# Loads of the last small expert's down-projection units in the MoE tail, and the matching waits of the tensor engine

A Trainium2 kernel in raw Bass, reviewed for correctness before it was run.

## The reference

~~~python
import math
import jax, jax.numpy as jnp
from jax import lax
import numpy as np
D_MODEL = 1024
BATCH = 1
SEQ = 256
DEPTH = 2
CHUNK = 64
HEAD_DIM = 64
RWKV_HEADS = 8
SB_HEADS = 8
RWKV_W = RWKV_HEADS * HEAD_DIM
SB_W = SB_HEADS * HEAD_DIM
D_MIX = RWKV_W + SB_W
DECAY_RANK = 32
ICLR_RANK = 32
VRES_RANK = 32
GATE_RANK = 96
D_FF = 3584
N_EXPERTS = 8
TOP_K = 2
SB_BLOCK = 128
NORM_EPS = 1e-6
LNX_EPS = 64e-5
DECAY_SCALE = math.exp(-0.5)
kernel_name = 'hybrid_rwkv7_stickbreaking_moe_block'
def _rwkv_cols(has_vres):
    return 3 * RWKV_W + DECAY_RANK + ICLR_RANK + GATE_RANK + (VRES_RANK if has_vres else 0)
def _rmsnorm(x, g):
    xf = x.astype(jnp.float32)
    y = xf * lax.rsqrt(jnp.mean(xf * xf, axis=-1, keepdims=True) + NORM_EPS)
    return (y * g.astype(jnp.float32)).astype(x.dtype)
def _heads(t, n_heads):
    return t.reshape(t.shape[:-1] + (n_heads, t.shape[-1] // n_heads))
def _token_shift(p, mu):
    prev = jnp.pad(p, ((0, 0), (1, 0), (0, 0)))[:, :-1]
    return p + mu * (prev - p)
def _rwkv7_scan(r, w, k, v, z, b):
    def step(S, inp):
        r_t, w_t, k_t, v_t, z_t, b_t = inp
        Sz = jnp.einsum('bhvk,bhk->bhv', S, z_t)
        S = S * w_t[:, :, None, :] + Sz[..., None] * b_t[:, :, None, :] + v_t[..., None] * k_t[:, :, None, :]
        return S, jnp.einsum('bhvk,bhk->bhv', S, r_t)
    B, T, H, N = r.shape
    xs = (jnp.moveaxis(r, 1, 0), jnp.moveaxis(w, 1, 0), jnp.moveaxis(k, 1, 0),
          jnp.moveaxis(v, 1, 0), jnp.moveaxis(z, 1, 0), jnp.moveaxis(b, 1, 0))
    _, ys = lax.scan(step, jnp.zeros((B, H, N, N), jnp.float32), xs)
    return jnp.moveaxis(ys, 0, 1)
def _rwkv7_group(proj, p, v_first):
    f32 = jnp.float32
    has_vres = v_first is not None
    sizes = [RWKV_W] * 3 + [DECAY_RANK, ICLR_RANK, GATE_RANK] + ([VRES_RANK] if has_vres else [])
    parts = jnp.split(_token_shift(proj, p['mu']), [int(o) for o in np.cumsum(sizes)[:-1]], axis=-1)
    r, k, v, w_dn, a_dn, g_dn = parts[:6]
    decay = jnp.exp(-DECAY_SCALE * jax.nn.sigmoid((p['decay0'] + jnp.tanh(w_dn) @ p['decay_up']).astype(f32)))
    iclr = jax.nn.sigmoid((p['iclr0'] + a_dn @ p['iclr_up']).astype(f32))
    gate = (jax.nn.sigmoid(g_dn) @ p['gate_up']).astype(f32)
    if has_vres:
        v = v + (v_first - v) * jax.nn.sigmoid(p['vres0'] + parts[6] @ p['vres_up'])
    else:
        v_first = v
    r, k, v = r.astype(f32), k.astype(f32), v.astype(f32)
    kk = _heads(k * p['k_k'], RWKV_HEADS)
    kk = kk * lax.rsqrt(jnp.maximum(jnp.sum(kk * kk, axis=-1, keepdims=True), 1e-12))
    k = k * (1.0 + (iclr - 1.0) * p['k_a'])
    rh, kh, vh = _heads(r, RWKV_HEADS), _heads(k, RWKV_HEADS), _heads(v, RWKV_HEADS)
    wh, ah = _heads(decay, RWKV_HEADS), _heads(iclr, RWKV_HEADS)
    y = _rwkv7_scan(rh, wh, kh, vh, -kk, kk * ah)
    mean = jnp.mean(y, axis=-1, keepdims=True)
    var = jnp.mean(jnp.square(y - mean), axis=-1, keepdims=True)
    y = ((y - mean) * lax.rsqrt(var + LNX_EPS)).reshape(r.shape) * p['lnx_g'] + p['lnx_b']
    bonus = (jnp.sum(rh * kh * p['r_k'], axis=-1, keepdims=True) * vh).reshape(r.shape)
    return (y + bonus) * gate, v_first
def _stick_breaking(q, k, v):
    B, T, H, N = q.shape
    f32 = jnp.float32
    qh = jnp.transpose(q, (0, 2, 1, 3)).astype(f32) * (N ** -0.5)
    kh = jnp.transpose(k, (0, 2, 1, 3)).astype(f32)
    vh = jnp.transpose(v, (0, 2, 1, 3)).astype(f32)
    nb = T // SB_BLOCK
    q_blocks = jnp.transpose(qh.reshape(B, H, nb, SB_BLOCK, N), (2, 0, 1, 3, 4))
    kpos = jnp.arange(T)
    def block(args):
        qb, i = args
        qpos = i * SB_BLOCK + jnp.arange(SB_BLOCK)
        z = jnp.einsum('bhqd,bhkd->bhqk', qb, kh)
        mask = kpos[None, :] < qpos[:, None]
        log_keep = jnp.where(mask, jax.nn.log_sigmoid(-z), 0.0)
        between = lax.cumsum(log_keep, axis=3, reverse=True) - log_keep
        att = jnp.where(mask, jnp.exp(jax.nn.log_sigmoid(z) + between), 0.0)
        return jnp.einsum('bhqk,bhkd->bhqd', att, vh)
    o = lax.map(block, (q_blocks, jnp.arange(nb)))
    return jnp.transpose(o, (1, 0, 3, 2, 4)).reshape(B, T, H, N)
def _mixer(h, p, v_first):
    proj = h @ p['w_in']
    n_rwkv = p['mu'].shape[0]
    y_a, v_first = _rwkv7_group(proj[..., :n_rwkv], p, v_first)
    q, k, v = jnp.split(proj[..., n_rwkv:], 3, axis=-1)
    o = _stick_breaking(_heads(q, SB_HEADS), _heads(k, SB_HEADS), _heads(v, SB_HEADS))
    o = o * lax.rsqrt(jnp.mean(o * o, axis=-1, keepdims=True) + NORM_EPS)
    y_b = o.reshape(h.shape[:-1] + (SB_W,)) * p['sb_g']
    y = jnp.concatenate([y_a, y_b], axis=-1).astype(h.dtype) @ p['w_out']
    return y, v_first
def _swiglu(h, w_gate, w_up, w_down):
    return (jax.nn.silu(h @ w_gate) * (h @ w_up)) @ w_down
def _moe(h, router, w_gate, w_up, w_down):
    B, T, D = h.shape
    hf = h.reshape(B * T, D)
    logits = (hf @ router).astype(jnp.float32)
    top_v, top_i = lax.top_k(logits, TOP_K)
    gates = jax.nn.softmax(top_v, axis=-1)
    dense_gate = jnp.sum(jax.nn.one_hot(top_i, N_EXPERTS, dtype=jnp.float32) * gates[..., None], axis=1)
    dense_gate = dense_gate.astype(h.dtype)
    out = jnp.zeros_like(hf)
    for e in range(N_EXPERTS):
        out = out + dense_gate[:, e:e + 1] * _swiglu(hf, w_gate[e], w_up[e], w_down[e])
    return out.reshape(B, T, D)
def _gain(key, n):
    return 1.0 + 0.05 * jax.random.normal(key, (n,), jnp.float32)
def _normal(key, shape, scale):
    return scale * jax.random.normal(key, shape, jnp.float32)
def _init_layer(key, l):
    ks = jax.random.split(key, 24)
    has_vres = l > 0
    n_rwkv = _rwkv_cols(has_vres)
    s = '_' + str(l)
    p = {}
    p['mix_pre' + s] = _gain(ks[0], D_MODEL)
    p['w_in' + s] = _normal(ks[1], (D_MODEL, n_rwkv + 3 * SB_W), D_MODEL ** -0.5)
    p['mu' + s] = jax.random.uniform(ks[2], (n_rwkv,), jnp.float32)
    p['decay0' + s] = _normal(ks[3], (RWKV_W,), 1.0)
    p['decay_up' + s] = _normal(ks[4], (DECAY_RANK, RWKV_W), DECAY_RANK ** -0.5)
    p['iclr0' + s] = _normal(ks[5], (RWKV_W,), 0.5)
    p['iclr_up' + s] = _normal(ks[6], (ICLR_RANK, RWKV_W), ICLR_RANK ** -0.5)
    p['gate_up' + s] = _normal(ks[7], (GATE_RANK, RWKV_W), GATE_RANK ** -0.5)
    if has_vres:
        p['vres0' + s] = _normal(ks[8], (RWKV_W,), 0.5)
        p['vres_up' + s] = _normal(ks[9], (VRES_RANK, RWKV_W), VRES_RANK ** -0.5)
    p['k_k' + s] = 0.85 + _normal(ks[10], (RWKV_W,), 0.05)
    p['k_a' + s] = 1.0 + _normal(ks[11], (RWKV_W,), 0.05)
    p['r_k' + s] = _normal(ks[12], (RWKV_HEADS, HEAD_DIM), 0.1)
    p['lnx_g' + s] = _gain(ks[13], RWKV_W)
    p['lnx_b' + s] = _normal(ks[14], (RWKV_W,), 0.02)
    p['sb_g' + s] = _gain(ks[15], SB_W)
    p['w_out' + s] = _normal(ks[16], (D_MIX, D_MODEL), D_MIX ** -0.5)
    p['mix_post' + s] = _gain(ks[17], D_MODEL)
    p['ffn_pre' + s] = _gain(ks[18], D_MODEL)
    if l % 2 == 0:
        p['ff_gate' + s] = _normal(ks[19], (D_MODEL, D_FF), D_MODEL ** -0.5)
        p['ff_up' + s] = _normal(ks[20], (D_MODEL, D_FF), D_MODEL ** -0.5)
        p['ff_down' + s] = _normal(ks[21], (D_FF, D_MODEL), D_FF ** -0.5)
    else:
        p['router' + s] = _normal(ks[19], (D_MODEL, N_EXPERTS), D_MODEL ** -0.5)
        p['moe_gate' + s] = _normal(ks[20], (N_EXPERTS, D_MODEL, D_FF), D_MODEL ** -0.5)
        p['moe_up' + s] = _normal(ks[21], (N_EXPERTS, D_MODEL, D_FF), D_MODEL ** -0.5)
        p['moe_down' + s] = _normal(ks[22], (N_EXPERTS, D_FF, D_MODEL), D_FF ** -0.5)
    p['ffn_post' + s] = _gain(ks[23], D_MODEL)
    return p
def setup_inputs(seed: int = 0) -> dict:
    key = jax.random.key(seed)
    ks = jax.random.split(key, DEPTH + 1)
    params = {'x': jax.random.normal(ks[0], (BATCH, SEQ, D_MODEL), jnp.float32)}
    for l in range(DEPTH):
        params.update(_init_layer(ks[l + 1], l))
    return params
def reference(x,
              mix_pre_0, w_in_0, mu_0, decay0_0, decay_up_0, iclr0_0, iclr_up_0, gate_up_0,
              k_k_0, k_a_0, r_k_0, lnx_g_0, lnx_b_0, sb_g_0, w_out_0, mix_post_0,
              ffn_pre_0, ff_gate_0, ff_up_0, ff_down_0, ffn_post_0,
              mix_pre_1, w_in_1, mu_1, decay0_1, decay_up_1, iclr0_1, iclr_up_1, gate_up_1,
              vres0_1, vres_up_1,
              k_k_1, k_a_1, r_k_1, lnx_g_1, lnx_b_1, sb_g_1, w_out_1, mix_post_1,
              ffn_pre_1, router_1, moe_gate_1, moe_up_1, moe_down_1, ffn_post_1):
    layers = [
        dict(mix_pre=mix_pre_0, w_in=w_in_0, mu=mu_0, decay0=decay0_0, decay_up=decay_up_0,
             iclr0=iclr0_0, iclr_up=iclr_up_0, gate_up=gate_up_0, k_k=k_k_0, k_a=k_a_0,
             r_k=r_k_0, lnx_g=lnx_g_0, lnx_b=lnx_b_0, sb_g=sb_g_0, w_out=w_out_0,
             mix_post=mix_post_0, ffn_pre=ffn_pre_0, ffn=(ff_gate_0, ff_up_0, ff_down_0),
             ffn_post=ffn_post_0),
        dict(mix_pre=mix_pre_1, w_in=w_in_1, mu=mu_1, decay0=decay0_1, decay_up=decay_up_1,
             iclr0=iclr0_1, iclr_up=iclr_up_1, gate_up=gate_up_1, vres0=vres0_1, vres_up=vres_up_1,
             k_k=k_k_1, k_a=k_a_1, r_k=r_k_1, lnx_g=lnx_g_1, lnx_b=lnx_b_1, sb_g=sb_g_1,
             w_out=w_out_1, mix_post=mix_post_1, ffn_pre=ffn_pre_1,
             ffn=(router_1, moe_gate_1, moe_up_1, moe_down_1), ffn_post=ffn_post_1),
    ]
    v_first = None
    for l in range(DEPTH):
        p = layers[l]
        y, v_first = _mixer(_rmsnorm(x, p['mix_pre']), p, v_first)
        x = x + _rmsnorm(y, p['mix_post'])
        hn = _rmsnorm(x, p['ffn_pre'])
        f = _swiglu(hn, *p['ffn']) if l % 2 == 0 else _moe(hn, *p['ffn'])
        x = x + _rmsnorm(f, p['ffn_post'])
    return x
_drawn_inputs = setup_inputs
def setup_inputs(seed=0):
    import zlib
    import numpy as np
    out = dict(_drawn_inputs(seed))
    spreads = {}
    factors = {}
    for name, (base, spread) in spreads.items():
        noise = np.random.default_rng([zlib.crc32(name.encode()), seed]).standard_normal(out[name].shape)
        drawn = base * np.exp(spread * noise) if base else spread * noise
        out[name] = __import__('jax').numpy.asarray(drawn.astype(out[name].dtype))
    for name, factor in factors.items():
        out[name] = (out[name] * factor).astype(out[name].dtype)
    return out
~~~

## The kernel before

This version passed the check below.

Parts that the change does not touch are left out, as marked.

~~~python
import math
from contextlib import ExitStack
import numpy as np
import concourse.bass as bass
import concourse.mybir as mybir
F32, F32R, I32 = mybir.dt.float32, mybir.dt.float32r, mybir.dt.int32
ALU, ACT, AX = mybir.AluOpType, mybir.ActivationFunctionType, mybir.AxisListType
P = 128
TOK, D, F = 256, 1024, 3584
TT = TOK // P
KD = D // P
HD = 64
RW = 512
G = RW // P
NSB = 8
LO_WA, LO_G = 64, 96
RANK = 32
NE, BIG, SMALL, EXTRA = 8, 96, 64, 6
SEL = BIG + SMALL
COLS, SMALL_AT, LAST_AT = 24, 12, 24
MAX_PAIRS = NE // 2 + EXTRA
FB = 512
NB = F // FB
TG = 32
BIG_GROUPS, SMALL_GROUPS = BIG // TG, SMALL // TG
QF = F // 4
HALF = QF // 2
ROWS = F // 2 // P
SLOTS, STEPS, DOWNS = 8, 2 * KD, 8
UNITS = STEPS + DOWNS
FT = 256
NF = F // FT
NC = TOK // HD
HB = HD // 2
MID = HB - 1
LEVELS = 6
DECAY_SCALE = math.exp(-0.5)
NORM_EPS, LNX_EPS = 1e-6, 64e-5
MASKED = -1e30
EXP_LN_TABLE = 6
ROW = dict(mu=0, decay0=14, iclr0=18, vres0=22, k_k=26, k_a=30, r_k=34, lnx_g=38, lnx_b=42, sb_g=46,
           mix_pre=50, ffn_pre=58)
NROWS = 66
LAYER_INPUTS = ["mix_pre", "w_in", "mu", "decay0", "decay_up", "iclr0", "iclr_up", "gate_up", "k_k",
                "k_a", "r_k", "lnx_g", "lnx_b", "sb_g", "w_out", "mix_post", "ffn_pre"]
INPUTS = (["x"] + [n + "_0" for n in LAYER_INPUTS + ["ff_gate", "ff_up", "ff_down", "ffn_post"]]
          + [n + "_1" for n in LAYER_INPUTS + ["vres0", "vres_up", "router", "moe_gate", "moe_up",
                                               "moe_down", "ffn_post"]])
SIGNALS = """x_loaded params_loaded prepared cols_mm cols_ready coef_ready ups_zero ups_loaded
# ... lines 50 to 66 left out
class Stream:
    def __init__(self, s, part, token_tiles, slot0, credit):
        self.T, self.slot0, self.credit = token_tiles, slot0, credit
        self.gu_loaded = [s[part + "gu_loaded0"], s[part + "gu_loaded1"]]
        self.d_loaded = [s[part + "d_loaded0"], s[part + "d_loaded1"]]
        self.gu_hi = s[part + "gu_hi"]
        self.gu_lo = s[part + "gu_lo"]
        self.d_hi = s[part + "d_hi"]
        self.d_lo = s[part + "d_lo"]
        self.gu_mm = s[part + "gu_mm"]
        self.silu = s[part + "silu"]
        self.h_done = s[part + "h_done"]
        self.tr_mm = s[part + "tr_mm"]
        self.hT_hi = s[part + "hT_hi"]
        self.hT_lo = s[part + "hT_lo"]
        self.dn_mm = s[part + "dn_mm"]
def build(nc, a, out):
    with ExitStack() as ctx:
        s = {n: ctx.enter_context(nc.semaphore(n)) for n in SIGNALS}
        mw_loaded = [s[f"mw_loaded{i}"] for i in range(4)]
        bank = [ctx.enter_context(nc.psum_tensor(f"bank{i}", [P, 512], F32)) for i in range(8)]
# ... lines 88 to 110 left out
        at = top[0]
        hT_small, = place(at, ("hT_small", [2, ROWS, SMALL_GROUPS, TG], F32))
        vf, = place(at + 4 * D, ("vf", [G, TOK], F32))
        gpre, = place(at + 4 * D, ("gpre", [D], F32))
# ... lines 115 to 175 left out
        unit5, unit6, unit7, hT_big, h_big, small_next = place(
            starts["gu_hi"], ("unit5", [F], F32), ("unit6", [F], F32), ("unit7", [F], F32),
            ("hT_big", [2, ROWS, BIG_GROUPS, TG], F32), ("h_big", [BIG_GROUPS, QF], F32), ("small_next", [KD, SMALL], F32))
        unit0, unit1 = place(starts["gu_hi"] + 6 * 16384 - 8 * F, ("unit0", [F], F32), ("unit1", [F], F32))
        assert starts["small_next"] + 4 * KD * SMALL <= starts["unit0"]
        units = [unit0, unit1, unit2, unit3, unit4, unit5, unit6, unit7]
        unit_loaded = [s[f"unit_loaded{i}"] for i in range(SLOTS)]
        cnt_s, key, expert_s, caps, over, rank, pos_s, sel_s, gate_s, cand, onehot, perm, one, val, sums = place(
            starts["up_gate"], ("cnt_s", [NE], F32), ("key", [NE], F32), ("expert_s", [NE], F32),
# ... lines 185 to 200 left out
        def vtile(l, g):
            return vf[:, g] if l == 0 else rkv[:, 8 + g]
        def xn_half(t, half):
            return xn[:, t, half * 512:(half + 1) * 512]
        def x_half(t, half):
            return x[:, t, half * 512:(half + 1) * 512]
        def post_src(m, t, half):
            if m in (0, 2):
                return bank[6 - 2 * t + half][:]
            if m == 1:
                return bank[4 + 2 * t + half][:]
            return bank[LAST_BANKS[2 * t + half]][:]
        def acc_piece(n):
            return acc[:, n // 2, (n % 2) * 512:(n % 2 + 1) * 512]
        def post_tmp(m, t, half):
            return scr[:, t, half] if m == 2 else xn_half(t, half)
        ff = Stream(s, "ff_", 2, 1, 0)
        def each_pair(eng, step):
            step(-1, False, True)
            eng.wait_ge(s["table_ready"], 2)
            before_last = eng.value_load(table[0:1, LAST_AT:LAST_AT + 1], min_val=NE // 2 - 2,
                                         max_val=MAX_PAIRS - 2)
            with eng.Fori(0, before_last) as prev:
                step(prev, False, False)
            step(before_last, True, False)
            return before_last
        def count(prev, each, more):
            return prev * each + (each + more)
        def router_out(t):
            return bank[(6, 4)[t]][:, 0:NE]
        FIRST_BIG_BANKS = (5, 6)
        def first_big(j):
            return bank[FIRST_BIG_BANKS[j]][:, 0:4 * BIG].rearrange("p (k n) -> p k n", n=BIG)
        SCATTER_BANKS, LAST_BANKS, GATHER_BANKS = (6, 7, 6, 7), (0, 1, 2, 3), (7, 6, 7)
        GATHERED = ((0, 1, 2), (3, 4, 5), (6, 7))
        FIRST_SMALL_BANK, SEL_BANK, SMALL_Y_BANK = 7, 6, 6
        DOWN_AFTER = {3: 0, 7: 2, 10: 4, 13: 6}
        def w_at(m):
            return m + sum(2 for after_m in DOWN_AFTER if after_m < m)
        def d_at(d):
            return w_at([m for m in DOWN_AFTER if DOWN_AFTER[m] == d // 2 * 2][0]) + 1 + d % 2
        def first_w_at(m):
            return DOWNS + m
        def quarter(q):
            return slice(q * TG, (q + 1) * TG)
        def big_y(g, parts=slice(0, P)):
            return bank[4 + g // 2][parts, g % 2 * TOK:(g % 2 + 1) * TOK]
        def half_cols(half):
            return slice(half * HALF, (half + 1) * HALF)
        def used(prev, at):
            return count(prev, 2 * UNITS, at + 1 - DOWNS)
        def merge_no(l, level, r):
            return (l * (LEVELS - 1) + level - 1) * 2 + r
        halves = [slice(i * HD, (i + 1) * HD) for i in range(2)]
        def chunk(c):
            return slice(c * HD, (c + 1) * HD)
        def head(h):
            return slice(h * HD, (h + 1) * HD)
        def pair_of_heads(g):
            return slice(g * P, (g + 1) * P)
        Y_BANKS, G_BANKS, AT_BANKS, BK_BANKS = (2, 0), (3, 1), (4, 0), (4, 5, 4)
        def squares(of, r):
            return of[:, r].rearrange("p h q n -> p (h q) n")
        def direct(r):
            return ddT[:, r, 0].rearrange("p h q n -> p (h q) n")[:, :, 0:HB]
        def turned(r):
            return ddT[:, r, 0].rearrange("p h q n -> p (h q) n")[:, :, HB:HD]
        def whole(r):
            return ddT[:, r, 1].rearrange("p h q n -> p (h q) n")
        def level_no(l, level, r):
            return (l * (LEVELS - 2) + level - 1) * 2 + r
        def turned_no(l, level, r):
            return (l * (LEVELS - 1) + level) * 2 + r
# ... lines 274 to 276 left out
        NORM_BUSY, ROUTE_BUSY = (11, 3), (8, 6)
        DENSE_BUSY, MIXER_BUSY = 9, (29, 4, 1)
        XT_DONE = (0, KD, 3 * KD, 5 * KD)
# ... lines 280 to 282 left out
        PIECES = 13
        W_STEPS = PIECES + 4 + G
        PRODUCED = (2, 4, 6, 8, 10, 12, 14, 16, 18, 20, 22, 23, 25)
        PROJ = PRODUCED[-1]
# ... lines 287 to 310 left out
        def load_rows(eng, l):
            eng.wait_ge(s["prepared"], l + 1)
            nl = width(l) - 3 * RW - LO_WA
            def row(name, count, ap):
                eng.dma_start(rows[l][ROW[name]:ROW[name] + count], ap).then_inc(s["params_loaded"], 16)
            row("mu", 12, L("mu", l)[0:3 * RW].rearrange("(r p) -> r p", p=P))
            eng.dma_start(rows[l][12:13, 0:LO_WA], L("mu", l)[3 * RW:3 * RW + LO_WA].unsqueeze(0)
# ... lines 318 to 326 left out
        def _(sp):
            sp.dma_start(x[:], a["x"][0].rearrange("(t p) d -> p t d", p=P)).then_inc(s["x_loaded"], 16)
            def mixer_loads(l):
                for p in range(PIECES):
# ... lines 331 to 335 left out
                    sp.dma_start(in_raw(raw_gu, l, p), src.rearrange("(k p) n -> p k n", p=P)
                                 ).then_inc(mw_loaded[piece_slot(l, p)], 16)
                    if l == 0 and p == 3:
                        sp.wait_ge(s["params_loaded"], 16 * 13)
                        load_rows(sp, 1)
# ... lines 341 to 347 left out
            def load_gu(q, slot, wg, wu, f):
                for n, w in enumerate((wg, wu)):
                    sp.dma_start(raw_gu[:, slot, :, n * FT:(n + 1) * FT],
                                 w.rearrange("(k p) n -> p k n", p=P)[:, :, bass.ds(f * FT, FT)]
                                 ).then_inc(q.gu_loaded[slot], 16)
            def load_d(q, slot, wd, f):
                sp.dma_start(raw_d[:, slot], wd[bass.ds(f * FT, FT), :].rearrange("(c p) n -> p c n", p=P)
                             ).then_inc(q.d_loaded[slot], 16)
            mixer_loads(0)
            def slot_ff(f):
                return (f + ff.slot0) % 2
            dense = [L("ff_gate", 0), L("ff_up", 0), L("ff_down", 0)]
            out_half_used(sp, 0, 0)
            for name, k in (("ff_first_loaded", slice(0, KD // 2)), ("ff_gu_loaded" + str(slot_ff(0)),
                                                                     slice(KD // 2, KD))):
                for n, w in enumerate(dense[0:2]):
                    sp.dma_start(raw_gu[:, slot_ff(0), k, n * FT:(n + 1) * FT],
                                 w.rearrange("(k p) n -> p k n", p=P)[:, k, 0:FT]).then_inc(s[name], 16)
            out_half_used(sp, 0, 1)
            load_gu(ff, slot_ff(1), dense[0], dense[1], 1)
            sp.wait_ge(s["yT_done"], NC)
            load_d(ff, slot_ff(0), dense[2], 0)
            for f in range(2, 4):
                sp.wait_ge(s["ff_gu_lo"], 2 * (f - 1))
                load_gu(ff, slot_ff(f), dense[0], dense[1], f)
                if f > 2:
                    sp.wait_ge(s["ff_d_lo"], f - 2)
                load_d(ff, slot_ff(f - 1), dense[2], f - 1)
            with sp.Fori(2, NF // 2) as j:
                for v in range(2):
                    sp.wait_ge(s["ff_gu_lo"], 4 * j + 2 * v - 2)
                    load_gu(ff, slot_ff(v), dense[0], dense[1], 2 * j + v)
                    sp.wait_ge(s["ff_d_lo"], 2 * j + v - 2)
                    load_d(ff, slot_ff(v + 1), dense[2], 2 * j + v - 1)
            sp.wait_ge(s["ff_d_lo"], NF - 2)
            load_d(ff, slot_ff(NF - 1), dense[2], NF - 1)
            mixer_loads(1)
            def load_w(matrices, m, at):
                rows_of = matrices[m // KD].rearrange("(k p) n -> p k n", p=P)
                sp.dma_start(units[at % SLOTS][:], rows_of[:, m % KD]).then_inc(unit_loaded[at % SLOTS], 16)
            def load_d(w, d, at):
                rows_of = w[d // 4 * (F // 2):(d // 4 + 1) * (F // 2)].rearrange("(p e) n -> p (e n)", e=ROWS)
                sp.dma_start(units[at % SLOTS][:], rows_of[:, d % 4 * F:(d % 4 + 1) * F]
                             ).then_inc(unit_loaded[at % SLOTS], 16)
            first_expert = [a[n][0] for n in ("moe_gate_1", "moe_up_1", "moe_down_1")]
            sp.wait_ge(s["u_mm"], 2 * NC)
            load_w(first_expert, 0, 0)
            sp.wait_ge(s["yT_done"], 2 * NC)
            load_w(first_expert, 1, 1)
            load_w(first_expert, 2, 2)
            out_half_used(sp, 1, 0)
            load_w(first_expert, 3, 3)
            out_half_used(sp, 1, 1)
            for m in range(4, SLOTS - 1):
                load_w(first_expert, m, m)
            sp.wait_ge(s["x_ready"], 6)
            load_w(first_expert, SLOTS - 1, SLOTS - 1)
            def expert(at):
                e = sp.value_load(table[0:1, bass.ds(at, 1)], min_val=0, max_val=NE - 1)
                return [a[n][bass.ds(e, 1)].rearrange("o d f -> (o d) f")
                        for n in ("moe_gate_1", "moe_up_1", "moe_down_1")]
            def pair_loads(prev, last, first):
                def slot_free(at):
                    sp.wait_ge(s["unit_used"], used(prev, at - SLOTS))
                if first:
                    big = first_expert
                    for m in range(SLOTS, STEPS):
                        slot_free(first_w_at(m))
                        load_w(big, m, first_w_at(m))
                    sp.wait_ge(s["table_ready"], 1)
                else:
                    big, old_small = expert(prev + 1), expert(prev + SMALL_AT)
                    for m in range(STEPS):
                        slot_free(w_at(m))
                        load_w(big, m, w_at(m))
                        if m in DOWN_AFTER:
                            for d in (DOWN_AFTER[m], DOWN_AFTER[m] + 1):
                                slot_free(d_at(d))
                                load_d(old_small[2], d, d_at(d))
                small = expert(prev + (1 + SMALL_AT))
                for m in range(STEPS):
                    slot_free(UNITS + w_at(m))
                    load_w(small, m, w_at(m))
                    if m in DOWN_AFTER:
                        for d in (DOWN_AFTER[m], DOWN_AFTER[m] + 1):
                            slot_free(UNITS + d_at(d))
                            load_d(big[2], d, d_at(d))
                if last:
                    for d in range(DOWNS):
                        slot_free(2 * UNITS + d)
                        load_d(small[2], d, d)
                    sp.dma_start(gpost_end[:], L("ffn_post", 1).partition_broadcast(P)).then_inc(s["params_loaded"], 16)
            each_pair(sp, pair_loads)
            for t in range(TT):
                sp.wait_ge(s["x_ready"], 7 + t)
                sp.dma_start(out[0].rearrange("(t p) d -> p t d", p=P)[:, t], x[:, t]
                             ).then_inc(s["out_done"], 16)
            sp.wait_ge(s["out_done"], 32)
        @block.gpsimd
        def _(pool):
            step = [0]
            def link(ins):
                step[0] += 1
                ins.then_inc(s["pool_step"], 1)
                pool.wait_ge(s["pool_step"], step[0])
            def keep_where(out_ap, pattern, base, mult, compare=ALU.is_ge, fill=0.0):
                link(nc.gpsimd.affine_select(out=out_ap, in_=out_ap, compare_op=compare, fill=fill,
                                             base=base, pattern=pattern, channel_multiplier=mult))
            for l in range(2):
                nc.gpsimd.memset(rows[l][:], 0.0).then_inc(s["prepared"], 1)
            def zero_ups():
                for w in (up_dec, up_icl, up_gate, up_vres):
                    last = nc.gpsimd.memset(w[:], 0.0)
                last.then_inc(s["ups_zero"], 1)
            link(nc.gpsimd.memset(ident[:], 0.0))
            nc.gpsimd.affine_select(out=ident[:], in_=ident[:], compare_op=ALU.not_equal, fill=1.0,
                                    base=0, pattern=[[-1, P]], channel_multiplier=1
                                    ).then_inc(s["prepared"], 1)
            zero_ups()
            nc.gpsimd.memset(ones[:], 1.0)
            nc.gpsimd.memset(neg_ones[:], -1.0)
            nc.gpsimd.memset(heads1[:], 0.0)
            nc.gpsimd.memset(heads64[:], 0.0)
            nc.gpsimd.memset(up_mask[:], 1.0)
            nc.gpsimd.memset(neg_low[:], -1.0)
            nc.gpsimd.memset(eps[:, 0:1], LNX_EPS)
            nc.gpsimd.memset(eps[:, 1:2], NORM_EPS)
# ... lines 475 to 535 left out
        def _(act):
# ... lines 537 to 563 left out
            def norm(n):
                l, gain = n // 2, ROW["ffn_pre" if n % 2 else "mix_pre"]
                for k in range(KD):
                    if n == 3 and k // 2 % 2:
                        continue
                    act.wait_ge(s["xT_mm"], 4 * n + k // 2 + 1)
# ... lines 570 to 586 left out
            def mixer(l):
# ... lines 588 to 605 left out
                for b in range(14):
                    shift(b)
                    if b % 2 == 0:
                        split_w(l, b // 2 + 2)
                    if l == 0 and b == 7:
                        columns(1)
                act.wait_ge(s["shifted"], 14 * l + 13)
# ... lines 613 to 779 left out
            def post_squares(m, t, before_last=None, of=(0, 1)):
                for half in of:
                    if m == 3:
                        act.wait_ge(s["scatter_mm"], count(before_last, 4, 2 * t + half + 1))
                    if m in (0, 2):
                        act.wait_ge(s["wo_mm"], 4 * (m // 2) + 2 * t + half + 1)
# ... lines 786 to 842 left out
            def tiles(q, f0, load0, u0, local, next_split=True):
                for w in range(2):
# ... lines 845 to 849 left out
                    for t in range(q.T):
                        v = (w * q.T + t) % 2
                        u = u0 + w * q.T + t
                        if local or w or t:
                            silu_of(q, u, v)
                        if not (local == 0 and w == 0 and t == 0):
                            hT_of(q, u - 1, 1 - v)
                        if t == 0 and w and not next_split:
                            split_d(q, slot, f0 + w, load0 + 1, first=local + w < 2)
                    if next_split or not w:
# ... lines 860 to 893 left out
            def pair_step(prev, last, first):
                def gathered(r):
                    act.wait_ge(s["gather_mm"], count(prev, 3, r + 1))
                    ks = GATHERED[r]
                    both = bank[GATHER_BANKS[r]][:, 0:len(ks) * SEL].rearrange("p (k n) -> p k n", n=SEL)
# ... lines 899 to 904 left out
                else:
                    act.wait_ge(s["unit_used"], used(prev, -1))
                    act.wait_ge(s["xg_ready"], count(prev, 3, 0))
                    nc.scalar.copy(small_xg[:], small_next[:]).then_inc(s["small_xg_ready"], 1)
                silus(h_big, BIG_GROUPS, "big_gate_mm", count(prev, 5, 0),
                      used(prev, first_w_at(KD - 1) if first else w_at(KD - 1)), "big_silu")
                if not first:
# ... lines 912 to 917 left out
                if not last:
                    gathered(0)
                    gathered(1)
                silus(h_small, SMALL_GROUPS, "small_gate_mm", count(prev, 3, 0),
                      used(prev, UNITS + w_at(KD - 1)), "small_silu")
                if not last:
                    gathered(2)
                else:
                    exp_ln_table()
                act.wait_ge(s["unit_used"], used(prev, UNITS + d_at(DOWNS - 1)))
                for g in range(BIG_GROUPS):
                    for q in range(4):
                        done = nc.scalar.copy(y_big[quarter(g), q * TOK:(q + 1) * TOK], big_y(g, quarter(q)))
                done.then_inc(s["y_big_done"], 1)
                if last:
                    act.wait_ge(s["unit_used"], used(prev, 2 * UNITS + DOWNS - 1))
                    nc.scalar.copy(y_small[:], bank[SMALL_Y_BANK][:]).then_inc(s["y_small_done"], 1)
            before_last = each_pair(act, pair_step)
# ... lines 936 to 941 left out
        def _(dve):
# ... lines 943 to 964 left out
            def norm(n):
                l, gain = n // 2, ROW["ffn_pre" if n % 2 else "mix_pre"]
                for k in range(KD):
                    if n == 3 and k // 2 % 2 == 0:
                        continue
                    dve.wait_ge(s["xT_mm"], 4 * n + k // 2 + 1)
# ... lines 971 to 1003 left out
            def mixer(l):
                col = lambda name, g: cols[l][:, ROW[name] + g:ROW[name] + g + 1]
                split_w(l, 1)
                for b in range(14):
                    if l == 0 and b == 5:
                        masks()
                    m = P if b < 12 else low_m(l, b)
# ... lines 1011 to 1329 left out
            R = lambda i: route[:, i].rearrange("p (t e) -> p t e", t=TT)
# ... lines 1331 to 1455 left out
            def turns(of, to, groups, h_done, base, done):
                for half in range(2):
                    for g in range(groups):
                        dve.wait_ge(s[h_done], base + (2 * g + half + 1))
                        nc.vector.transpose(to[:, half, :, g], of[:, g, half_cols(half)].rearrange(
                            "p (r e) -> p e r", e=ROWS)).then_inc(s[done], 1)
            def pair_step(prev, last, first):
                if not first:
                    dve.wait_ge(s["sel_t_mm"], prev + 1)
                select_gates(prev + 1)
                if not last:
# ... lines 1467 to 1469 left out
                    else:
                        dve.wait_ge(s["gather_mm"], count(prev, 3, 0))
                    select(prev + 2)
                products(h_big, BIG_GROUPS, "big_silu", count(prev, 6, 0), "big_up_mm", count(prev, 5, 0),
                         used(prev, UNITS - 1), "big_h")
                turns(h_big, hT_big, BIG_GROUPS, "big_h", count(prev, 6, 0), "big_hT_done")
                for n in range(0 if first else 4):
                    dve.wait_ge(s["scatter_mm"], prev * 4 + (n + 1))
                    dve.wait_ge(s["acc_added"], count(prev, 4, 0))
                    TTop(acc_piece(n), acc_piece(n), bank[SCATTER_BANKS[n]][:], ALU.add).then_inc(s["acc_added"], 1)
                products(h_small, SMALL_GROUPS, "small_silu", count(prev, 4, 0), "small_up_mm", count(prev, 3, 0),
# ... lines 1481 to 1492 left out
        def _(pe):
# ... lines 1494 to 1519 left out
            def mixer(l):
                W = lambda half: raw_gu[:, (9 * l + 7 + half) % 2]
                def split(p):
                    pe.wait_ge(s["w_lo"], W_STEPS * l + p + 1)
                def project(b, p, c0, m):
                    if l == 0 and b == 2:
                        pe.wait_ge(s["cols_ready"], 1)
                    if b >= 4:
# ... lines 1528 to 1560 left out
                for p in range(6):
                    if p:
                        project_piece(p, 2 * p)
                    else:
                        project_first()
                    if l == 0 and p == 3:
                        columns(1)
                split(6)
# ... lines 1569 to 1632 left out
                def sb_z(p):
                    if p:
                        pe.wait_ge(s["o_copied"], l * NSB + 2 * p)
                    for part in range(2):
                        for hh in range(2):
                            o, kt, q = sb_scores(2 * p + hh)[part]
                            last = mm(o, kt, q, start=part == 0, stop=False, skip_group_check=True)
                    last.then_inc(s["z_mm"], 1)
                def sb_arg(p, hh):
# ... lines 1642 to 1862 left out
                def project_out(t, half, ks, first=False, final=False):
                    for n, k in enumerate(ks):
                        pe.wait_ge(s["mixed"], l * KD + (k - G if k >= G else k + G) + 1)
                        last = mm(post_src(2 * l, t, half), yo[:, k, t * P:(t + 1) * P],
                                  W(half)[:, k], start=first and n == 0, stop=final and n == len(ks) - 1)
                    if final:
                        last.then_inc(s["wo_mm"], 1)
# ... lines 1870 to 1898 left out
            def first_products(q):
                pe.wait_ge(s["xT_dve"], XT_DONE[1] + KD)
                for k in range(KD):
# ... lines 1902 to 1905 left out
                    for of in (xT_hi, xT_lo):
                        mm(bank[0][:], of[:, k, 0:P], gu_hi[:, q.slot0, k], start=k == 0 and of is xT_hi, stop=False)
                for k in range(KD):
                    if k == KD // 2:
# ... lines 1910 to 1914 left out
            def gu_products(q, u, v, slot, wait_split, tile, wait_bank, wait_rows):
# ... lines 1916 to 1920 left out
                for k in range(KD):
                    if wait_rows:
                        pe.wait_ge(s["xT_dve"], XT_DONE[1] + KD + k + 1)
                    if wait_split and k == KD // 2:
                        pe.wait_ge(q.gu_lo, 2 * tile + 2)
                    hi = xT_hi[:, k, t * P:(t + 1) * P]
# ... lines 1927 to 1937 left out
            def down_products(q, u, v, slot, tile, wait_split, first, final):
# ... lines 1939 to 1942 left out
                for half in range(2):
                    cl = slice(half * 512, (half + 1) * 512)
                    for c in range(2):
                        o = bank[y0 + half][:]
                        st, fi = first and c == 0, final and c == 1
                        mm(o, hT_hi[:, v, c], d_hi[:, slot, c, cl], start=st, stop=False)
                        mm(o, hT_hi[:, v, c], d_lo[:, slot, c, cl], start=False, stop=False)
# ... lines 1950 to 2031 left out
            def columns_of(m, w, xg, groups, ready, finished):
                k = m % KD
                for b in range(2 * groups):
                    ready(b)
                    g = b // 2
                    for q in range(4):
                        c0 = b % 2 * (F // 2) + q * HALF
                        last = mm(bank[b][quarter(q), 0:HALF], xg[:, k, g * TG:(g + 1) * TG], w[:, c0:c0 + HALF],
                                  start=k == 0, stop=k == KD - 1, skip_group_check=True)
                    if k == KD - 1 and b < 2 * groups - 1:
                        last.then_inc(finished[m // KD], 1)
                last.then_inc(s["unit_used"], 1)
# ... lines 2044 to 2046 left out
            def big_down(d, pair_of_units):
                for n in range(ROWS // 2):
                    for g in range(BIG_GROUPS):
                        for c in range(4):
                            last = mm(big_y(g, quarter(c)), hT_big[:, d // 4, d // 2 % 2 * (ROWS // 2) + n, g],
                                      row_of(pair_of_units, n, c, TOK), start=d == 0 and n == 0 and g % 2 == 0,
                                      stop=d == DOWNS - 2 and n == ROWS // 2 - 1, skip_group_check=True)
                    if n in (ROWS // 4, ROWS // 2 - 1):
                        last.then_inc(s["unit_used"], 1)
            def small_down(d, pair_of_units):
                for n in range(ROWS // 2):
                    for c in range(4):
                        last = mm(bank[SMALL_Y_BANK][quarter(c)],
                                  hT_small[:, d // 4, d // 2 % 2 * (ROWS // 2) + n, c % 2],
                                  row_of(pair_of_units, n, c // 2, FB), start=d == 0 and n == 0,
                                  stop=d == DOWNS - 2 and n == ROWS // 2 - 1, skip_group_check=True)
                    if n in (ROWS // 4, ROWS // 2 - 1):
                        last.then_inc(s["unit_used"], 1)
            keep_busy(bank[5], ROUTE_BUSY[1])
            pe.wait_ge(s["sel_done"], 1)
            for j in range(2):
                gather_big(j, FIRST_BIG_BANKS[j])
            def selections(i):
                pe.wait_ge(s["selg_done"], i + 1)
                for t in range(TT):
                    nc.tensor.transpose(bank[SEL_BANK][0:BIG, t * P:(t + 1) * P], selg_big[:, t], ident[:])
                    tr = nc.tensor.transpose(bank[SEL_BANK][:, TOK + t * P:TOK + (t + 1) * P],
                                             selg_small[:, t].rearrange("p z n -> p (z n)"), ident[:])
                tr.then_inc(s["sel_t_mm"], 1)
            def old_sum(n):
                mm(bank[LAST_BANKS[n]][:], ident[:], acc_piece(n), start=True, stop=False)
            def scatter_big(n, at, begun):
                mm(bank[at][:], selT_big[0:BIG, n // 2], y_big[0:BIG, n % 2 * 512:(n % 2 + 1) * 512],
                   start=not begun, stop=False)
            def scatter_small(n, at):
                t, rows_ = n // 2, slice((n % 2) * HD, (n % 2 + 1) * HD)
                mm(bank[at][:], selT_small[rows_, t], y_small[rows_], start=False, stop=True
                   ).then_inc(s["scatter_mm"], 1)
            def pair_step(prev, last, first):
                def unit(at):
                    pe.wait_ge(unit_loaded[at % SLOTS], count(prev, 2 * UNITS // SLOTS * 16, at // SLOTS * 16))
                    return units[at % SLOTS]
                def big_columns(m):
                    w = unit(first_w_at(m) if first else w_at(m))
                    if first and m % (KD // 2) == 0 and m < KD:
                        pe.wait_ge(s["first_xg_ready"], m // (KD // 2) + 1)
                    if m == 0 and not first:
                        pe.wait_ge(s["xg_ready"], count(prev, 3, 0))
                    def ready(b):
                        if m == 0 and not first:
                            if b < 4:
                                pe.wait_ge(s["small_h"], count(prev, 4, b + 1 - 4))
                            elif b == 4:
                                pe.wait_ge(s["y_big_done"], prev + 1)
                        if m == KD:
                            pe.wait_ge(s["big_silu"], count(prev, 6, b + 1))
                    columns_of(m, w, big_xg, BIG_GROUPS, ready, (s["big_gate_mm"], s["big_up_mm"]))
                def small_columns(m):
                    w = unit(UNITS + w_at(m))
                    if m == 0:
                        pe.wait_ge(s["small_xg_ready"], prev + 2)
                    def ready(b):
                        if m == 0:
                            pe.wait_ge(s["big_h"], count(prev, 6, b + 1))
                        if m == KD:
                            pe.wait_ge(s["small_silu"], count(prev, 4, b + 1))
                    columns_of(m, w, small_xg, SMALL_GROUPS, ready, (s["small_gate_mm"], s["small_up_mm"]))
                def scatter_old(n):
                    if n == 0:
                        pe.wait_ge(s["y_small_done"], prev + 1)
                        pe.wait_ge(s["y_big_done"], prev + 1)
                        pe.wait_ge(s["sel_t_done"], prev + 1)
                    else:
                        pe.wait_ge(s["acc_added"], count(prev, 4, 2))
                    for each in (n, n + 1):
                        scatter_big(each, SCATTER_BANKS[each], False)
                    for each in (n, n + 1):
                        scatter_small(each, SCATTER_BANKS[each])
                for m in range(STEPS):
# ... lines 2126 to 2130 left out
                    elif m in DOWN_AFTER:
                        d = DOWN_AFTER[m]
                        if d in (0, 4):
                            pe.wait_ge(s["small_hT_done"], count(prev, 4, d // 2 + 2 - 4))
                        small_down(d, [unit(d_at(d)), unit(d_at(d + 1))])
                for m in range(STEPS):
                    small_columns(m)
                    if m in (1, 2) and not first:
                        scatter_old(2 * m - 2)
                    if m == 4:
                        if not first:
                            pe.wait_ge(s["acc_added"], count(prev, 4, 3))
                        selections(prev + 1)
                    if m in (5, 6, 8) and not last:
                        r = (5, 6, 8).index(m)
                        if r == 0:
# ... lines 2147 to 2149 left out
                            else:
                                pe.wait_ge(s["acc_added"], count(prev, 4, 4))
                        elif r == 1:
                            pe.wait_ge(s["sel_t_done"], prev + 2)
                        else:
                            pe.wait_ge(s["xg_ready"], count(prev, 3, 1))
                        gather(r)
                    if m in DOWN_AFTER:
                        d = DOWN_AFTER[m]
                        if d in (0, 4):
                            pe.wait_ge(s["big_hT_done"], count(prev, 6, d // 4 * 3 + 3))
                        big_down(d, [unit(UNITS + d_at(d)), unit(UNITS + d_at(d + 1))])
                if last:
                    pe.wait_ge(s["acc_added"], count(prev, 4, 4))
                    for n in range(4):
                        pe.wait_ge(s["small_h"], count(prev, 4, n + 1))
                        old_sum(n)
                    pe.wait_ge(s["sel_t_done"], prev + 2)
                    for d in range(0, DOWNS, 2):
                        if d in (0, 4):
                            pe.wait_ge(s["small_hT_done"], count(prev, 4, d // 2 + 2))
                        if d == 2:
                            pe.wait_ge(s["y_big_done"], prev + 2)
                            for n in range(4):
                                scatter_big(n, LAST_BANKS[n], True)
                        small_down(d, [unit(2 * UNITS + d), unit(2 * UNITS + d + 1)])
                    pe.wait_ge(s["y_small_done"], prev + 2)
                    for n in range(4):
                        scatter_small(n, LAST_BANKS[n])
            each_pair(pe, pair_step)
def kernel(**inputs):
# ... lines 2181 to 2184 left out
    for name in INPUTS:
        array = np.ascontiguousarray(inputs[name])
        arrays["in_" + name] = array
        aps[name] = nc.dram_tensor("in_" + name, array.shape, mybir.dt.from_np(array.dtype),
                                   kind="ExternalInput").ap()
    out = nc.dram_tensor("out_0", (1, TOK, D), F32, kind="ExternalOutput").ap()
# ... lines 2191 to 2194 left out
~~~

## The change

In the final pair step, two of the eight down-projection units of the last small expert (units 4 and 6) are loaded as sixteen transfers of eight partitions each instead of one transfer of 128 partitions. All sixteen transfers raise the slot's existing `unit_loaded` semaphore. The tensor engine's wait for those two units is raised by the fifteen extra transfers, so the matmuls still start only when the whole unit is present. Every other load keeps its single transfer and its old count.

~~~diff
--- before.py
+++ after.py
@@ -233,8 +233,9 @@
             return bank[FIRST_BIG_BANKS[j]][:, 0:4 * BIG].rearrange("p (k n) -> p k n", n=BIG)
         SCATTER_BANKS, LAST_BANKS, GATHER_BANKS = (6, 7, 6, 7), (0, 1, 2, 3), (7, 6, 7)
         GATHERED = ((0, 1, 2), (3, 4, 5), (6, 7))
         FIRST_SMALL_BANK, SEL_BANK, SMALL_Y_BANK = 7, 6, 6
+        BY_EIGHTS = (4, 6)
         DOWN_AFTER = {3: 0, 7: 2, 10: 4, 13: 6}
         def w_at(m):
             return m + sum(2 for after_m in DOWN_AFTER if after_m < m)
         def d_at(d):
@@ -388,8 +389,13 @@
             def load_d(w, d, at):
                 rows_of = w[d // 4 * (F // 2):(d // 4 + 1) * (F // 2)].rearrange("(p e) n -> p (e n)", e=ROWS)
                 sp.dma_start(units[at % SLOTS][:], rows_of[:, d % 4 * F:(d % 4 + 1) * F]
                              ).then_inc(unit_loaded[at % SLOTS], 16)
+            def load_d_by_eights(w, d, at):
+                rows_of = w[d // 4 * (F // 2):(d // 4 + 1) * (F // 2)].rearrange("(p e) n -> p (e n)", e=ROWS)
+                for part in range(0, P, 8):
+                    sp.dma_start(units[at % SLOTS][part:part + 8], rows_of[part:part + 8, d % 4 * F:(d % 4 + 1) * F]
+                                 ).then_inc(unit_loaded[at % SLOTS], 16)
             first_expert = [a[n][0] for n in ("moe_gate_1", "moe_up_1", "moe_down_1")]
             sp.wait_ge(s["u_mm"], 2 * NC)
             load_w(first_expert, 0, 0)
             sp.wait_ge(s["yT_done"], 2 * NC)
@@ -434,9 +440,12 @@
                             load_d(big[2], d, d_at(d))
                 if last:
                     for d in range(DOWNS):
                         slot_free(2 * UNITS + d)
-                        load_d(small[2], d, d)
+                        if d in BY_EIGHTS:
+                            load_d_by_eights(small[2], d, d)
+                        else:
+                            load_d(small[2], d, d)
                     sp.dma_start(gpost_end[:], L("ffn_post", 1).partition_broadcast(P)).then_inc(s["params_loaded"], 16)
             each_pair(sp, pair_loads)
             for t in range(TT):
                 sp.wait_ge(s["x_ready"], 7 + t)
@@ -2083,9 +2092,11 @@
                 mm(bank[at][:], selT_small[rows_, t], y_small[rows_], start=False, stop=True
                    ).then_inc(s["scatter_mm"], 1)
             def pair_step(prev, last, first):
                 def unit(at):
-                    pe.wait_ge(unit_loaded[at % SLOTS], count(prev, 2 * UNITS // SLOTS * 16, at // SLOTS * 16))
+                    transfers = P // 8 if last and at - 2 * UNITS in BY_EIGHTS else 1
+                    pe.wait_ge(unit_loaded[at % SLOTS],
+                               count(prev, 2 * UNITS // SLOTS * 16, at // SLOTS * 16 + 16 * (transfers - 1)))
                     return units[at % SLOTS]
                 def big_columns(m):
                     w = unit(first_w_at(m) if first else w_at(m))
                     if first and m % (KD // 2) == 0 and m < KD:
~~~

## The check

The check is the build for the chip, then a run in the instruction-level simulator with its race detector on. The run must end, and the outputs must be finite and agree with the reference within bounds. The ways it can end:

A. it passes
B. a data race: two accesses to the same memory (SBUF, PSUM or DRAM) that nothing orders, a PSUM bank conflict among them
C. a semaphore race: a wait that different increments can meet, or an increment or clear that is not ordered with a wait and can change what the wait sees
D. deadlock or hang: instructions wait on each other for ever, whether the build finds the cycle, the simulator stops, or the run times out
E. NaN or inf turns up in an output or on the way
F. wrong values: finite, but they differ from the reference by more than the check allows
G. a read of memory that was never written or still holds another tile's data, or an access out of bounds
H. the build refuses the kernel: no space, an operand or instruction that the hardware rules do not allow, or a check of the builder such as low-precision accumulation
I. the chip stops the program with an error

## The review, before the run

**Semaphore counts (highest risk).** `load_d_by_eights` issues `range(0, P, 8)`, which is 16 DMAs of +16, so slots 4 and 6 gain 256 instead of 16.

The baseline count comes from `count(prev, 96, at // SLOTS * 16)`.
- The first step uses positions 8 to 47, which is 5 loads per slot.
- Each later step adds 6 loads per slot.
- The tail unit is therefore load 5 + 6(prev+1) + 1 = 6(prev+2), and its old wait was 96·prev + 192.

The new wait adds `16 * (transfers - 1)` = 240, giving 96·prev + 432. The semaphore reaches 96·prev + 176 before the tail and 96·prev + 432 after all sixteen transfers. The wait equals the full total, so no subset of the transfers can satisfy it. The Trainium skill's page on DMA bandwidth and descriptors warns that intermediate values of a shared DMA semaphore prove nothing; here only the complete sum is used.

**Which waits take the raised value.** The condition parses as `last and ((at - 2 * UNITS) in BY_EIGHTS)`. In the last step the column and big-down units have `at` at most `UNITS + w_at(15)` = 47, so the difference is at most -1. Only `unit(2 * UNITS + d)` with d = 4 or 6 matches. Positions 52 and 54 map to slots 4 and 6, the same slots that `load_d_by_eights(small[2], d, d)` fills. The tail is the last load on these slots, so no later wait is shifted. `each_pair` calls the first step with `last=False`, so the two cases never combine.

**Slot reuse.** `slot_free(2 * UNITS + d)` precedes both branches and covers all sixteen transfers. It waits for the tensor engine to use positions 44 and 46, the previous holders of slots 4 and 6. The earlier wait on that slot's semaphore has therefore already been met before any new increment. The transfers write disjoint partition ranges, so they do not race with each other.

**Reader.** `small_down(d, [unit(2 * UNITS + d), unit(2 * UNITS + d + 1)])` waits for both units of the pair before any matmul. Units 5 and 7 keep one transfer and the old count. In the code shown, only `unit` waits on `unit_loaded`.

**Shapes and layout.** The source view is the same `"(p e) n -> p (e n)"` of shape [128, 14336]. The slice `rows_of[part:part + 8, d % 4 * F:(d % 4 + 1) * F]` is [8, 3584] and matches `units[...][part:part + 8]`. The sixteen slices cover partitions 0 to 127 exactly once with identical data. Partition starts at multiples of 8 concern only DMA destinations. The kernel already loads into odd starts such as `rows[l][12:13, 0:LO_WA]`.

**DMA limits.** Each transfer is 8 rows of 14336 contiguous bytes, far below 65,535 descriptors per engine. Several transfers in flight on one semaphore, awaited at their total, already occur with `params_loaded` and `gu_loaded`.

**Deadlock.** SP gains no new wait. PE's wait is met by increments that do not depend on PE's later work. The `gpost_end` load still follows, and its semaphore is unchanged.

**Numerics and PSUM.** Matmul order, start and stop flags and banks are untouched.

**Least trusted place.** The sixteen transfers take their address from the run-time expert `e` plus a different constant each time, which adds 30 dynamic-address DMAs on SP. If builder registers were held per distinct address the build could run out. The baseline already emits many such addresses for each expert, in both a loop body and an unrolled tail. The largest wait also grows: `before_last` is at most 8, so it becomes 1200 instead of 960. Nothing shown limits a semaphore to less than that.

Chances: A 93%, B 1%, C 1.5%, D 1%, E 0.5%, F 0.5%, G 0.5%, H 1.5%, I 0.5%.

Forecast: A

## The result

The version passed the check. It also gave the right result on a Trainium2 chip.

## Which parts matter

Each of these was run through the same check:

- the change without its part at lines 2087 to 2087 (from `pe.wait_ge(unit_loaded[at % SLOTS], count(prev, 2 * UNITS // SLOTS * 1`) of the kernel before: failed with a semaphore race ("SemaphoreRace: PE (I-11920) waits for semaphore $211 unit_loaded4 >= 384, which can be met by SP (I-1208) (incremented it to 384) and also by SP (I-1271) (incremented it to 624): on hardware the wait may pass after either.")

## Why

**The count against the wait.** `UNITS` is 24 and `SLOTS` is 8, so `2 * UNITS // SLOTS * 16` is 96. Tail units 4 and 6 sit at positions 52 and 54, both with `at // SLOTS * 16` equal to 96. The old wait is therefore 96·prev + 192.

Before the tail, slots 4 and 6 stand at 96·prev + 176. `for part in range(0, P, 8):` issues sixteen transfers of +16 each, which brings them to 96·prev + 432. The new term `16 * (transfers - 1)` adds 240, so the wait is 96·prev + 432. Only the complete set of transfers reaches it, in whatever order they finish.

**What the run without this part shows.** With the old wait line left in place, the check failed: "waits for semaphore $211 unit_loaded4 >= 384, which can be met by SP (I-1208) (incremented it to 384) and also by SP (I-1271) (incremented it to 624)". These numbers fit prev = 2: the old wait is 96·2 + 192 = 384 and the full total is 96·2 + 432 = 624. One transfer out of sixteen lifts 368 to 384. The transfers run unordered, so the old wait said nothing about which partitions were present. The raised wait is the part that keeps the change correct.

**Earlier waits on the same slot.** Sixteen increments could also disturb an older wait on that semaphore. `slot_free(2 * UNITS + d)` stands before both branches and waits for positions 44 and 46 to be used. PE raises `unit_used` for a position only after its own `unit` wait for that position, at 96·prev + 176, has passed. The new increments therefore start when no earlier wait on the slot is open. The same line keeps the transfers from overwriting a unit still being read.

**Which waits are raised.** In the last step, the largest position before the tail is `UNITS + w_at(15)`, which is 47, so `at - 2 * UNITS` is negative there. Only d = 4 and d = 6 match `BY_EIGHTS`, the same tuple that SP tests. A test on `at % SLOTS` would have asked 240 too many of every wait on those slots before the tail in the last step, and PE would have stalled (not run). Using `transfers` in place of `transfers - 1` would have made these two waits ask for 16 more than ever arrives (not run).

**The data.** The sixteen slices `rows_of[part:part + 8, ...]` go to `units[at % SLOTS][part:part + 8]`. Together they cover partitions 0 to 127 once, from the same view that `load_d` uses, so the matmuls read the same bytes as before. `small_down(d, [unit(2 * UNITS + d), unit(2 * UNITS + d + 1)])` evaluates both waits before its first matmul.

**Not settled.** The failing message names slot 4 only; slot 6 follows by the same arithmetic. It fits prev = 2, the lower bound `NE // 2 - 2` of `before_last`; larger trip counts, up to 8, are not shown by it. No timing is shown, so whether the split makes the load faster is open.

## On a chip

The simulator pass left open how the increments of small transfers arrive on silicon: by the Trainium skill's DMA page on why a DMA increments its semaphore by 16, an SP transfer of eight partitions uses at most eight engines, and the issuing sequencer writes the remaining counts, at least eight, at once, without waiting for data. The full total is therefore the only safe value, and the code waits for exactly that. The chip run gave the right result, but it used the raised wait; no chip run of the old wait is shown.

## The review in hindsight

The review was right. The deciding step was to compute both sides: "The semaphore reaches 96·prev + 176 before the tail and 96·prev + 432 after all sixteen transfers", then "The wait equals the full total, so no subset of the transfers can satisfy it." The run with the old wait line confirms these figures through 384 and 624 at prev = 2.

The review also closed the reverse danger, that the extra increments meet an older wait, by citing `slot_free`. It named positions 44 and 46 but did not work out their `unit_used` counts. Its least trusted place, the build's handling of thirty more run-time addresses on SP, gave no trouble: the build and the run both passed.

## What to carry to other kernels

When one DMA is split into several that run unordered on the same semaphore, raise every matching wait to the full total, since a smaller value can be met by different subsets of the transfers. Compute the semaphore before and after the split transfers with real loop counts, and compare the wait with the final value. Then check that no other increment that is not ordered with the raised wait can change what it sees, that the extra increments cannot change what an earlier wait on that semaphore sees, and that no later wait on it keeps the old count.
